# A change to a kernel

A Trainium2 kernel in raw Bass. Each change is traced through the code before it is run; then its result is given, and at the end why.

## The inputs

From the reference program:

~~~python
D_MODEL = 1024
BATCH = 1
SEQ = 1024
DEPTH = 1
D_MIX = D_MODEL
GROUP_WIDTH = D_MIX // 4
BLOCK_Q = 128
SB_HEADS = 4
SB_HEAD_DIM = GROUP_WIDTH // SB_HEADS
DA_HEADS = 4
DA_V_DIM = GROUP_WIDTH // DA_HEADS
DA_QK_DIM = DA_V_DIM // 2
DA_SUBLN_EPS = 1e-5
CONV_WIDTH = 3
RW_HEADS = 4
RW_HEAD_DIM = GROUP_WIDTH // RW_HEADS
RW_DECAY_RANK = 32
RW_A_RANK = 32
RW_GATE_RANK = 64
RW_LN_EPS = 64e-5
REL_BUCKETS = 32
REL_MAX_DIST = 128
N_EXPERTS = 16
N_EXPERT_GROUPS = 4
EXPERTS_PER_GROUP = N_EXPERTS // N_EXPERT_GROUPS
TOP_K = 2
D_EXPERT = 256
LN_EPS = 1e-5
DEEPNORM_ALPHA = (2 * DEPTH) ** 0.25
DEEPNORM_BETA = (8 * DEPTH) ** -0.25
SB_COLS = 3 * GROUP_WIDTH
DA_COLS = 3 * GROUP_WIDTH
SC_COLS = 3 * GROUP_WIDTH
RW_COLS = 3 * GROUP_WIDTH + RW_DECAY_RANK + RW_A_RANK + RW_GATE_RANK
P_IN = SB_COLS + DA_COLS + SC_COLS + RW_COLS
IN_SPLITS = [SB_COLS, SB_COLS + DA_COLS, SB_COLS + DA_COLS + SC_COLS]
kernel_name = 'hybrid_parallel_groups_grouped_moe'
~~~

The reference program's inputs, by name, type and shape:

~~~text
x: float32 [1, 1024, 1024]
w_in: float32 [1, 1024, 3200]
w_out: float32 [1, 1024, 1024]
da_lambda: float32 [1, 4, 32]
da_subln: float32 [1, 64]
sc_conv: float32 [1, 3, 256]
rw_mu: float32 [1, 896]
rw_vecs: float32 [1, 7, 256]
rw_w_up: float32 [1, 32, 256]
rw_a_up: float32 [1, 32, 256]
rw_g_up: float32 [1, 64, 256]
ln_gain: float32 [1, 2, 1024]
ln_bias: float32 [1, 2, 1024]
rel_bias: float32 [32, 4]
router_w: float32 [1024, 16]
router_b: float32 [16]
moe_w_in: float32 [1, 16, 1024, 512]
moe_w_down: float32 [1, 16, 256, 1024]
~~~

## The kernel

This version passes the check below. Parts that the changes do not touch are left out, as marked.

~~~python
import math
from contextlib import ExitStack
import numpy as np
import concourse.bass as bass
from concourse import mybir
F32 = mybir.dt.float32
I32 = mybir.dt.int32
ALU = mybir.AluOpType
ACT = mybir.ActivationFunctionType
AX = mybir.AxisListType
D, T, P = 1024, 1024, 128
KD = D // P
NT = T // P
GW = 256
HD = 64
RW_COLS = 3 * GW + 128
P_IN = 9 * GW + RW_COLS
NE, FE = 16, 256
EPG = 4
ALPHA = 2 ** 0.25
LAM_INIT = 0.8 - 0.6
DECAY = math.exp(-0.5)
NEG = -1e30
BLOCKS = NE + (2 * T - NE) // P
NBP = 32
SB0, DA0, SC0, RW0 = 0, 3 * GW, 6 * GW, 9 * GW
BUCKETS, MAX_DIST = 32, 128
LT5 = 3 * P
RW_SHARE = 1.0
IDENT, SU, UI, SL, ONES, BO, BM, M1, M1T, MB, NEGD, SCANM, NCST = 0, 1, 2, 3, 4, 5, 6, 7, 8, 9, 15, 16, 17
def constants():
    r = np.arange(P)
    row, col = r[:, None], r[None, :]
    c = np.zeros((P, NCST, P), np.float32)
    c[:, IDENT] = row == col
    c[:, SU] = row < col
    c[:, UI] = row <= col
    c[:, SL] = row > col
    c[:, ONES] = 1
    c[:, BO] = row // HD == col // HD
    c[:, BM] = (row // HD == col // HD) / HD
    def level(b):
        return (row // (2 * b) == col // (2 * b)) & (row // b % 2 == 1) & (col // b % 2 == 0)
    c[:, M1] = level(1)
    c[:, M1T] = level(1).T
    for n in range(6):
        c[:, MB + n] = level(2 << n)
    c[:, NEGD] = np.where(row > col, 0.0, NEG)
    c[:, SCANM] = np.broadcast_to(col != 0, (P, P))
    d = 2 * P - 1 - np.arange(LT5)
    n = np.maximum(d, 0)
    nf = np.maximum(n, 1).astype(np.float32)
    big = 16 + (np.log(nf / np.float32(16)) / np.float32(math.log(MAX_DIST / 16)) * np.float32(16)).astype(np.int32)
    bucket = np.where(n < 16, n, np.minimum(big, BUCKETS - 1))
    hot = np.zeros((BUCKETS + 1, LT5), np.float32)
    hot[bucket[d >= 0], np.nonzero(d >= 0)[0]] = 1
    hot[BUCKETS, d < 0] = NEG
    s = np.zeros((P, 64), np.float32)
    s[:, 0:NBP] = np.arange(NBP)
    s[0:32, 32] = -2.0
    s[32:, 32] = -1.0
    s[:, 33], s[:, 34], s[:, 35] = 64e-5, 1e-5, 1.0
    tok = (np.arange(NT)[None, :] * P + r[:, None]).astype(np.int32)
    return {"c_mats": c.reshape(P, NCST * P), "c_hot": hot, "c_small": s, "c_tok": tok}
def layer_kernel(nc, x, w_in, w_out, da_lambda, da_subln, sc_conv, rw_mu, rw_vecs, rw_w_up, rw_a_up, rw_g_up,
# ... lines 66 to 68 left out
    with ctx:
        ctx.enter_context(nc.allow_non_contiguous_dma("small parameter columns"))
        def sb(name, shape, dt=F32):
            return ctx.enter_context(nc.sbuf_tensor(name, shape, dt))
        def sem(name):
            return ctx.enter_context(nc.semaphore(name))
        bias_d = nc.dram_tensor("bias_d", [4, P * LT5], F32)
        x1_d = nc.dram_tensor("x1_d", [T, D], F32)
        y_d = nc.dram_tensor("y_d", [BLOCKS * P, D], F32)
        slot_d = nc.dram_tensor("slot_d", [NBP * P, 1], I32)
        cst = sb("cst", [P, NCST, P])
        small = sb("small", [P, 64])
# ... lines 81 to 93 left out
        stat = sb("stat", [P, 64])
        mixT = sb("mixT", [P, 8, T])
        qk = sb("qk", [P, 8, T])
        vt = sb("vt", [P, NT, 2 * GW])
# ... lines 98 to 101 left out
        def region(at, *dims):
            n = 1
            for d in dims:
                n *= d
            v = arena[:, at:at + n]
            if len(dims) == 2:
                return v.rearrange("p (a b) -> p a b", a=dims[0])
            if len(dims) == 3:
                return v.rearrange("p (a b c) -> p a b c", a=dims[0], b=dims[1])
            return v
        def C(i):
            return cst[:, i, :]
        pz = [ctx.enter_context(nc.psum_tensor(f"pz{i}", [P, 1024], F32)) for i in range(2)]
        pb = [ctx.enter_context(nc.psum_tensor(f"pb{i}", [P, 512], F32)) for i in range(4)]
        bank = [pz[0][:, 0:512], pz[0][:, 512:1024], pz[1][:, 0:512], pz[1][:, 512:1024]] + [b[:, :] for b in pb]
        names = """kk_scale ln_done rw_rstd da_rstd var_ready row_rstd mats_in consts zeroed x_turned xT_ready fill_done fill_evac mix_diff mixed low_exp low_ready aux_done aux_evac
            aux_devac conv_u conv_done sq_ready decay_ready decays bonus_ready rwe_done
            bias_up bias_rows bias_evac bias_st bias_far
            x_init rw_init mean_done centred squared var_done rw_out
            sb_z sb_soft sb_log sb_w da_z da_max da_prob da_attn at_t at_wT at_o at_evac
            da_sq da_ms da_done lam_prod lam_exp rw_fill rw_evac rw_copied rw_vevac
            wout_in op_done op_sum x1_ready x1_st x1_t x1_tev rl_done rl_ev route_exp route_sel cnt_done
            slot_zero slot_sc slot_in gather up_done exp_g gated h_t h_tev down_done y_ev xg_t xg_tev
            fin_ready out_st gb_in ids_ready vchain achain pchain""".split()
        S = {n: sem(n) for n in names}
        x_in = [sem(f"x_in{i}") for i in range(2)]
        w_arr = [sem(f"w_arr{i}") for i in range(4)]
        wv_in = sem("wv_in")
        t5_in = sem("t5_in")
        xr_in = [sem(f"xr_in{i}") for i in range(2)]
        wd_in = [sem(f"wd_in{i}") for i in range(2)]
        we_in = [sem(f"we_in{i}") for i in range(2)]
        xg_in = [sem(f"xg_in{i}") for i in range(2)]
        y_st = [sem(f"y_st{i}") for i in range(2)]
        yg_in = [sem(f"yg_in{i}") for i in range(2)]
        block = ctx.enter_context(nc.Block())
        xT = region(0, KD, T)
        wring = region(8192, 4, KD, P)
        xs = region(12288, 2, T)
        wv = region(12288, KD, 512)
        tiles = []
# ... lines 143 to 150 left out
        NTILE, V_AT = len(tiles), 13
        NFILL = 2 * NTILE + NT
        rw_order = [6, 2, 3, 0, 1, 4, 5]
        def fill_of(t):
            return 2 * t + (NT if t >= V_AT else 0)
# ... lines 156 to 167 left out
        NCONST = 17
# ... lines 169 to 174 left out
        KEYS = ["LT", "L", "RbT", "AkT", "RkT", "AkV"]
# ... lines 176 to 186 left out
        NRW = len(rw_fills)
# ... lines 188 to 191 left out
        def da_logits(it, m):
            i = items[it][1]
            c0 = 512 * (it % 2) if i < 4 else 0
            return pz[m][:, c0:c0 + (i + 1) * P]
        items = [("sb", i, hh) for i in range(NT) for hh in range(4)] + [("da", i, hh) for i in range(NT) for hh in range(4)]
        NI, NSB = len(items), len(items) // 2
        turn_at, halves = [], 0
        for _, i, _ in items:
            turn_at.append(halves)
            halves += 1 + i // 4
        def evacuator(g):
            return "act" if rw_fills[g][2] in ("Ta", "Tb", "Tk", "Tv", "AkV", "U", "Y") else "dve"
        evacs = {e: [sum(evacuator(f) == e for f in range(g + 1)) for g in range(NRW)] for e in ("act", "dve")}
        def rw_operands(g):
            m, h, key = rw_fills[g]
            lev = int(key[-1]) if key[-1].isdigit() else 0
            need = {"AkV": "AkT", "U": "XT5", "RP": "U", "NG": "U", "S0": "NG", "S1": "S0", "Y": "S0"}.get(key)
            if key[0] == "W":
                need = f"X{lev - 1}" if lev else "LT"
            elif key[0] == "X":
                need = f"W{lev}"
            return max(g - 2, at[m, h, need] if need else 0)
        def parts(it):
            return 1 + items[it][1] // 4
        def make_plan():
            lanes = {}
            HOP = 0.15
            def add(eng, step, cost, *deps):
                lanes.setdefault((eng, step[0]), []).append((step, cost, [d for d in deps if d]))
            def vec(n):
                return 0.06 + n / 960
            def sca(n):
                return 0.2 + n / 1200
# ... lines 225 to 298 left out
        x1 = region(0, NT, T)
        gb = qk[:, 0:4, :]
# ... lines 301 to 308 left out
        xg = [mixT[:, i, :] for i in range(2)]
        xgT = [mixT[:, 2 + i, :].rearrange("p (k t) -> p k t", k=KD) for i in range(2)]
        yb = [mixT[:, 4 + i, :] for i in range(2)]
        hb = [mixT[:, 6, i * 512:i * 512 + 256] for i in range(2)]
        eb = [mixT[:, 6, i * 512 + 256:i * 512 + 512] for i in range(2)]
        hTb = [mixT[:, 7, i * 256:(i + 1) * 256].rearrange("p (k t) -> p k t", k=2) for i in range(2)]
        slots = sb("slots", [P, 2, NT], I32)
        gates = sb("gates", [P, 2, NT])
        ids = sb("ids", [P, NBP], I32)
        slot_tok = sb("slot_tok", [P, NBP], I32)
        @block.sync
        def _(sp):
            const = S["consts"]
            sp.dma_start(cst[:, :, :], c_mats.rearrange("p (i c) -> p i c", c=P)).then_inc(S["mats_in"], 16)
            def load_w(t):
                if t >= 4:
                    sp.wait_ge(S["fill_done"], fill_of(t - 4) + 2)
                c0 = tiles[t][0]
                sp.dma_start(wring[:, t % 4], w_in[0, :, c0:c0 + P].rearrange("(k p) c -> p k c", p=P)).then_inc(w_arr[t % 4], 16)
            for i in range(NT):
# ... lines 329 to 331 left out
                if i < 4:
                    load_w(i)
            sp.dma_start(small[:, :], c_small).then_inc(const, 16)
            sp.dma_start(tok[:, :], c_tok).then_inc(const, 16)
            sp.dma_start(mu[:, :], rw_mu.rearrange("o (j p) -> p (o j)", p=P)).then_inc(const, 16)
# ... lines 337 to 349 left out
                sp.dma_start(subg[HD * h:HD * h + HD, :], da_subln.rearrange("o p -> p o")).then_inc(const, 16)
            sp.wait_ge(S["x_turned"], 16)
            sp.dma_start(wv[:, :, 0:GW], w_in[0, :, SB0 + 2 * GW:SB0 + 3 * GW].rearrange("(k p) c -> p k c", p=P)).then_inc(wv_in, 16)
            sp.dma_start(wv[:, :, GW:], w_in[0, :, DA0 + 2 * GW:DA0 + 3 * GW].rearrange("(k p) c -> p k c", p=P)).then_inc(wv_in, 16)
            for t in range(4, NTILE):
                if t == 6:
                    sp.wait_ge(S["bias_evac"], 4)
                    sp.dma_start(bias_d[:, :].rearrange("h (p m) -> p h m", p=P), brows).then_inc(S["bias_st"], 16)
                load_w(t)
            sp.wait_ge(S["bias_st"], 16)
            sp.wait_ge(S["fill_done"], 2 * V_AT + NT)
            for h in range(4):
                src = bass.AP(bias_d, h * P * LT5 + P - 1, [[LT5 - 1, P], [1, 2 * P]])
                sp.dma_start(t5[:, h, :], src).then_inc(t5_in, 16)
            sp.wait_ge(S["sb_z"], NSB)
            for n, g in enumerate((ln_gain, ln_bias)):
                for l in range(2):
                    sp.dma_start(gb[:, 2 * l + n, :], g[0, l, :].partition_broadcast(P)).then_inc(S["gb_in"], 16)
            sp.wait_ge(S["rw_out"], 1)
            sp.dma_start(wout, w_out[0].rearrange("(k p) n -> p k n", p=P)).then_inc(S["wout_in"], 16)
            sp.wait_ge(S["da_z"], 2 * (NI - NSB))
            for i in range(NT):
                if i >= 2:
                    sp.wait_ge(S["op_sum"], i - 1)
                sp.dma_start(xr[:, i % 2], x[0, i * P:(i + 1) * P, :]).then_inc(xr_in[i % 2], 16)
                if i >= 1:
                    sp.wait_ge(S["x1_ready"], i)
                    sp.dma_start(x1_d[(i - 1) * P:i * P, :], x1[:, i - 1, :]).then_inc(S["x1_st"], 16)
            sp.wait_ge(S["x1_ready"], NT)
            sp.dma_start(x1_d[(NT - 1) * P:, :], x1[:, NT - 1, :]).then_inc(S["x1_st"], 16)
            sp.wait_ge(S["ids_ready"], 1)
            for b in range(BLOCKS):
                e = sp.value_load(ids[0:1, b:b + 1], min_val=0, max_val=NE - 1)
                if b >= 2:
                    sp.wait_ge(S["up_done"], b - 1)
                sp.dma_start(weu[b % 2], moe_w_in[0, bass.ds(e, 1), :, :].rearrange("o (k p) n -> p (o k) n", p=P)).then_inc(we_in[b % 2], 16)
                if b >= 2:
                    sp.wait_ge(S["down_done"], b - 1)
                sp.dma_start(wed[b % 2], moe_w_down[0, bass.ds(e, 1), :, :].rearrange("o (k p) n -> p (o k) n", p=P)).then_inc(wd_in[b % 2], 16)
                if b >= 2:
                    sp.wait_ge(S["y_ev"], 2 * (b - 1))
                    sp.dma_start(y_d[(b - 2) * P:(b - 1) * P, :], yb[b % 2]).then_inc(y_st[b % 2], 16)
            for b in (BLOCKS - 2, BLOCKS - 1):
                sp.wait_ge(S["y_ev"], 2 * (b + 1))
                sp.dma_start(y_d[b * P:(b + 1) * P, :], yb[b % 2]).then_inc(y_st[b % 2], 16)
            for i in range(NT):
                sp.wait_ge(S["fin_ready"], i + 1)
                sp.dma_start(out[0, i * P:(i + 1) * P, :], x1[:, i, :]).then_inc(S["out_st"], 16)
            sp.wait_ge(S["out_st"], 16 * NT)
        @block.gpsimd
        def _(pool):
            pool.memset(rw[:, :, 0:1], 0.0)
            pool.memset(ids[:, :], 0).then_inc(S["zeroed"], 1)
            pool.wait_ge(S["zeroed"], 1)
            pool.dma_start(slot_d[:, :].rearrange("(b p) o -> p (b o)", p=P), ids[:, :]).then_inc(S["slot_zero"], 16)
            for m, s in enumerate(rw_order):
                pool.wait_ge(S["fill_evac"], 2 * (m + 1))
                if m >= 4:
                    pool.wait_ge(S["mixed"], m - 3)
                pool.tensor_tensor(mixT[:, m % 4, :], rw[:, s, 0:T], rw[:, s, 1:T + 1], ALU.subtract).then_inc(S["mix_diff"], 1)
            pool.wait_ge(S["fill_evac"], 26)
            for j in range(2):
                pool.tensor_tensor(sc[:, 2 + j, :], sc[:, 2 + j, :], sc[:, 4 + j, :], ALU.mult).then_inc(S["conv_u"], 1)
            for m in range(NT // 2):
                for h in range(2):
                    pool.wait_ge(S["rw_evac"], evacs["dve"][at[m, h, "L"]])
                    idb = C(IDENT).unsqueeze(1).to_broadcast([P, 4, P])
                    cb = cbs[h]
                    pool.tensor_tensor(cb["X"], cb["X"], idb, ALU.add)
                    pool.tensor_tensor(cb["XT"], cb["LT"], C(M1T).unsqueeze(1).to_broadcast([P, 4, P]), ALU.mult).then_inc(S["pchain"], 1)
                    pool.wait_ge(S["pchain"], 2 * m + h + 1)
                    pool.tensor_tensor(cb["XT"], cb["XT"], idb, ALU.add).then_inc(S["rw_init"], 1)
            pool.wait_ge(S["ids_ready"], 1)
            pool.wait_ge(S["slot_zero"], 16)
            for i in range(NT):
                for s in range(2):
                    pool.indirect_dma_start(slot_d[:, :], bass.IndirectOffsetOnAxis(ap=slots[:, s, i:i + 1], axis=0),
                                            tok[:, i:i + 1], None).then_inc(S["slot_sc"], 16)
            pool.wait_ge(S["slot_sc"], 16 * 2 * NT)
            pool.dma_start(slot_tok[:, :], slot_d[:, :].rearrange("(b p) o -> p (b o)", p=P)).then_inc(S["slot_in"], 16)
            pool.wait_ge(S["slot_in"], 16)
            pool.wait_ge(S["x1_st"], 16 * NT)
            for b in range(BLOCKS):
                if b >= 2:
                    pool.wait_ge(S["xg_t"], b - 1)
                pool.indirect_dma_start(xg[b % 2], None, x1_d[:, :],
                                        bass.IndirectOffsetOnAxis(ap=slot_tok[:, b:b + 1], axis=0)).then_inc(xg_in[b % 2], 16)
            nst = [(BLOCKS + 1) // 2, BLOCKS // 2]
            for i in range(2):
                pool.wait_ge(y_st[i], 16 * nst[i])
            for i in range(NT):
                if i >= 2:
                    pool.wait_ge(S["fin_ready"], i - 1)
                for s in range(2):
                    pool.indirect_dma_start(mixT[:, 2 * (i % 2) + s, :], None, y_d[:, :],
                                            bass.IndirectOffsetOnAxis(ap=slots[:, s, i:i + 1], axis=0)).then_inc(yg_in[i % 2], 16)
        @block.scalar
        def _(act):
            nc.scalar.preload_act_table_set("natural_log_exp_and_others")
            A = nc.scalar.activation
            act.wait_ge(S["consts"], 16 * NCONST)
            act.wait_ge(S["lam_prod"], 1)
            A(lam[:, 2:4], lam[:, 0:2], ACT.Exp).then_inc(S["lam_exp"], 1)
            def evac(n):
                kind, t, half = fills[n]
                act.wait_ge(S["fill_done"], n + 1)
                src = bank[4 + n % 4]
                if kind == "v":
                    A(vt[:, t, :], src, ACT.Copy).then_inc(S["fill_evac"], 1)
                else:
                    if t == V_AT and half == 0:
                        act.wait_ge(S["bias_st"], 16)
                    if n == NFILL - 8:
                        act.wait_ge(S["rwe_done"], 1)
                    A(tiles[t][1][:, half * 512:(half + 1) * 512], src, ACT.Copy, scale=tiles[t][2]).then_inc(S["fill_evac"], 1)
            for n in range(NFILL):
                evac(n)
                if n == 15:
                    act.wait_ge(S["mixed"], 1)
                    A(rw[0:32, 6, 1:T + 1], rw[0:32, 6, 1:T + 1], ACT.Exp, scale=-2.0)
                    A(rw[64:128, 6, 1:T + 1], rw[64:128, 6, 1:T + 1], ACT.Exp, scale=-1.0).then_inc(S["low_exp"], 1)
                if n == 18:
                    act.wait_ge(S["mixed"], 7)
                    for a in range(12):
# ... lines 474 to 476 left out
                        if what < 2:
                            A(dst, bank[a % 4], ACT.Exp, bias=stat[:, 2 * what + j:2 * what + j + 1], scale=-1.0).then_inc(S["aux_evac"], 1)
                        else:
                            A(dst, bank[a % 4], ACT.Copy).then_inc(S["aux_evac"], 1)
                if n == 29:
                    act.wait_ge(S["aux_devac"], 4)
                    A(S2, S2, ACT.Ln).then_inc(S["ln_done"], 1)
                    act.wait_ge(S["ln_done"], 1)
                    A(S2, S2, ACT.Exp, scale=-0.5).then_inc(S["kk_scale"], 1)
                if n == 28:
                    act.wait_ge(S["decay_ready"], 1)
# ... lines 488 to 493 left out
            def soft(it):
                n, p = (items[it][1] + 1) * P, it % 2
                act.wait_ge(S["sb_z"], it + 1)
                if it >= 2:
                    act.wait_ge(S["sb_log"], it - 1)
                A(bufE[p][:, 0:n], pz[p][:, 0:n], ACT.Abs).then_inc(S["achain"], 1)
                links[0] += 2
                act.wait_ge(S["achain"], links[0] - 1)
                A(bufE[p][:, 0:n], bufE[p][:, 0:n], ACT.Exp, scale=-1.0).then_inc(S["achain"], 1)
                act.wait_ge(S["achain"], links[0])
                A(bufE[p][:, 0:n], bufE[p][:, 0:n], ACT.Ln, bias=1.0).then_inc(S["sb_soft"], 1)
            def probs(it, m):
                _, i, _ = items[it]
                n, p = (i + 1) * P, it % 2
                act.wait_ge(S["da_max"], 2 * (it - NSB) + m + 1)
                act.wait_ge(S["at_t"], turn_at[it - 1])
                A((bufS, bufE)[m][p][:, 0:n], da_logits(it, m), ACT.Exp, bias=stat[:, 16 + 4 * p + m:17 + 4 * p + m],
                  accum_out=stat[:, 18 + 4 * p + m:19 + 4 * p + m]).then_inc(S["da_prob"], 1)
            def turned_act(it, part):
                i, p = items[it][1], it % 2
                act.wait_ge(S["at_t"], turn_at[it] + part + 1)
                if it >= 2:
                    act.wait_ge(S["at_o"], it - 1)
                k0, k1 = 4 * part, min(i + 1, 4 * part + 4)
                A(bufT[p][:, k0:k1, :], bank[4][:, 0:(k1 - k0) * P].rearrange("p (k t) -> p k t", t=P), ACT.Copy).then_inc(S["at_wT"], 1)
# ... lines 519 to 534 left out
            def rw_norm_act():
                for q in range(4):
                    j, half = q // 2, q % 2
                    act.wait_ge(S["centred"], q + 1)
                    A(S1[:, j, half * 512:(half + 1) * 512], rV[:, j, half * 512:(half + 1) * 512], ACT.Square).then_inc(S["squared"], 1)
                for q in range(4):
                    j, half = q // 2, q % 2
                    act.wait_ge(S["var_done"], q + 1)
                    a = A(S2[:, j, half * 512:(half + 1) * 512], bank[6 + q % 2], ACT.Ln, bias=small[:, 33:34])
                    a.then_inc(S["rw_vevac"], 1)
                act.wait_ge(S["rw_vevac"], 4)
                A(S2, S2, ACT.Exp, scale=-0.5).then_inc(S["rw_rstd"], 1)
# ... lines 547 to 569 left out
            act.wait_ge(S["ln_done"], 2)
            A(PT2, PT2, ACT.Exp, scale=-0.5).then_inc(S["da_rstd"], 1)
            def row_scale(n):
                act.wait_ge(S["var_ready"], n + 1)
                A(stat[:, 14:15], stat[:, 13:14], ACT.Ln, bias=small[:, 34:35]).then_inc(S["ln_done"], 1)
                act.wait_ge(S["ln_done"], n + 3)
                A(stat[:, 14:15], stat[:, 14:15], ACT.Exp, scale=-0.5).then_inc(S["row_rstd"], 1)
            row_scale(0)
            for i in range(NT):
# ... lines 579 to 586 left out
                act.wait_ge(S["rl_done"], i + 1)
                A(rl[:, i, :], bank[6][:, 0:NE], ACT.Exp, scale=-1.0).then_inc(S["rl_ev"], 1)
            def xg_copy(b):
                act.wait_ge(S["xg_t"], b + 1)
                if b >= 2:
                    act.wait_ge(S["up_done"], b - 1)
                for c in range(2):
                    a = A(xgT[b % 2][:, 4 * c:4 * c + 4, :], bank[c].rearrange("p (k t) -> p k t", t=P), ACT.Copy)
                a.then_inc(S["xg_tev"], 1)
            def gate_exp(b):
                act.wait_ge(S["up_done"], b + 1)
                A(eb[b % 2], bank[4 + b % 2][:, 0:FE], ACT.Exp, scale=-1.0).then_inc(S["exp_g"], 1)
            act.wait_ge(S["ids_ready"], 1)
            xg_copy(0)
            for b in range(BLOCKS):
                gate_exp(b)
                if b + 1 < BLOCKS:
                    xg_copy(b + 1)
                act.wait_ge(S["h_t"], b + 1)
                A(hTb[b % 2], bank[6][:, 0:FE].rearrange("p (k t) -> p k t", t=P), ACT.Copy).then_inc(S["h_tev"], 1)
                act.wait_ge(S["down_done"], b + 1)
                if b >= 2:
                    act.wait_ge(y_st[b % 2], 16 * (b // 2))
                A(yb[b % 2][:, 0:512], bank[2], ACT.Copy).then_inc(S["y_ev"], 1)
            for i in range(NT):
                row_scale(NT + i)
        @block.vector
        def _(v):
            V = nc.vector
            chain = [0]
            def link(ins):
                chain[0] += 1
                ins.then_inc(S["vchain"], 1)
                v.wait_ge(S["vchain"], chain[0])
            TT, TS, STT = V.tensor_tensor, V.tensor_scalar, V.scalar_tensor_tensor
            def sigmoid(a):
                link(TS(a, a, 1.0, None, ALU.add))
                return V.reciprocal(a, a)
# ... lines 625 to 629 left out
            link(V.memset(bias_l, 1.0))
            V.tensor_copy(bias_l[0:BUCKETS], relb[:, :].unsqueeze(2).to_broadcast([BUCKETS, 4, P])).then_inc(S["bias_up"], 1)
            link(TT(lp[:, 0:3:2, :], lp[:, 0:3:2, :], lp[:, 1:4:2, :], ALU.mult))
            V.tensor_reduce(lam[:, 0:2], lp[:, 0:3:2, :], AX.X, ALU.add).then_inc(S["lam_prod"], 1)
# ... lines 634 to 710 left out
            def bc(i):
                return C(i).unsqueeze(1).to_broadcast([P, 4, P])
# ... lines 713 to 779 left out
            def logits(it, m):
                _, i, hh = items[it]
                n, p = (i + 1) * P, it % 2
                near = min(n, 2 * P)
                z = da_logits(it, m)
                if it == NSB and m == 0:
                    v.wait_ge(t5_in, 64)
                v.wait_ge(S["da_z"], 2 * (it - NSB) + m + 1)
                link(TT(z[:, n - near:n], z[:, n - near:n], t5[:, hh, 2 * P - near:2 * P], ALU.add))
                V.tensor_reduce(stat[:, 16 + 4 * p + m:17 + 4 * p + m], z, AX.X, ALU.max, negate=True).then_inc(S["da_max"], 1)
            def combine(it, step):
                _, i, hh = items[it]
                n, p = (i + 1) * P, it % 2
                r = stat[:, 40 + 4 * p:44 + 4 * p]
                if step == "c1":
                    v.wait_ge(S["da_prob"], 2 * (it - NSB) + 2)
                    link(V.reciprocal(r[:, 0:2], stat[:, 18 + 4 * p:20 + 4 * p]))
                    link(TT(r[:, 2:3], r[:, 1:2], lam[:, 4:5], ALU.mult))
                    link(TS(bufS[p][:, 0:n], bufS[p][:, 0:n], r[:, 0:1], None, ALU.mult))
                else:
                    STT(bufS[p][:, 0:n], bufE[p][:, 0:n], r[:, 2:3], bufS[p][:, 0:n], ALU.mult, ALU.add).then_inc(S["da_attn"], 1)
# ... lines 801 to 824 left out
            def norm(s, dst, l):
                norms[0] += 1
                bn = stat[:, 0:12].rearrange("p (c k) -> p c k", k=6)
                for c in range(2):
                    last = V.bn_stats(bn[:, c, :], s[:, c * 512:(c + 1) * 512])
                link(last)
                V.bn_aggr(stat[:, 12:14], bn).then_inc(S["var_ready"], 1)
                v.wait_ge(S["row_rstd"], norms[0])
                link(TS(s, s, stat[:, 12:13], stat[:, 14:15], ALU.subtract, ALU.mult))
                link(TT(s, s, gb[:, 2 * l, :], ALU.mult))
                return TT(dst, s, gb[:, 2 * l + 1, :], ALU.add)
# ... lines 836 to 845 left out
            def r3(n):
                return rt[:, n * 128:(n + 1) * 128].rearrange("p (i e) -> p i e", i=NT)
# ... lines 848 to 863 left out
            def ranks(val, rank, n):
                for j in range(EPG):
                    last = V.memset(rank[:, :, j], float(EPG - 1 - j))
                link(last)
                for a in range(EPG):
                    for b in range(a + 1, EPG):
                        link(TT(cmp_[:, 0:n], val[:, :, a], val[:, :, b], ALU.is_ge))
                        TT(rank[:, :, b], rank[:, :, b], cmp_[:, 0:n], ALU.add)
                        link(TT(rank[:, :, a], rank[:, :, a], cmp_[:, 0:n], ALU.subtract))
# ... lines 873 to 911 left out
            eh = mixT[:, 7, 0:NBP * NE].rearrange("p (b e) -> p b e", b=NBP)
            v.wait_ge(S["op_done"], NT)
            link(TT(eh, small[:, 0:NBP].unsqueeze(2).to_broadcast([P, NBP, NE]), ends.unsqueeze(1).to_broadcast([P, NBP, NE]), ALU.is_ge))
            ef = rt2[:, 416:448]
            link(V.tensor_reduce(ef, eh, AX.X, ALU.add))
            link(TS(ef, ef, float(NE - 1), None, ALU.min))
            v.wait_ge(S["slot_zero"], 16)
            V.tensor_copy(ids[:, :], ef).then_inc(S["ids_ready"], 1)
            def gated(b):
                v.wait_ge(S["exp_g"], b + 1)
                g, e, h = bank[4 + b % 2], eb[b % 2], hb[b % 2]
                if b >= 2:
                    v.wait_ge(S["h_t"], b - 1)
                link(sigmoid(e))
                link(TT(e, e, g[:, 0:FE], ALU.mult))
                TT(h, e, g[:, FE:2 * FE], ALU.mult).then_inc(S["gated"], 1)
            gated(0)
            for b in range(BLOCKS):
                if b + 1 < BLOCKS:
                    gated(b + 1)
                v.wait_ge(S["down_done"], b + 1)
                if b >= 2:
                    v.wait_ge(y_st[b % 2], 16 * (b // 2))
                V.tensor_copy(yb[b % 2][:, 512:1024], bank[3]).then_inc(S["y_ev"], 1)
            for i in range(NT):
                v.wait_ge(yg_in[i % 2], 32 * (i // 2 + 1))
                ya, yb2 = mixT[:, 2 * (i % 2), :], mixT[:, 2 * (i % 2) + 1, :]
                s = x1[:, i, :]
                link(TS(s, s, ALPHA, None, ALU.mult))
                link(TS(ya, ya, gates[:, 0, i:i + 1], None, ALU.mult))
                link(STT(ya, yb2, gates[:, 1, i:i + 1], ya, ALU.mult, ALU.add))
                link(TT(s, s, ya, ALU.add))
                norm(s, s, 1).then_inc(S["fin_ready"], 1)
        @block.tensor
        def _(pe):
            MM = nc.tensor.matmul
            def turn(o, i):
                return nc.tensor.transpose(o, i, C(IDENT))
            pe.wait_ge(S["mats_in"], 16)
# ... lines 951 to 1075 left out
            def sb_scores(it):
                _, i, hh = items[it]
                h, j, n, p = hh % 2, hh // 2, (i + 1) * P, it % 2
                if it >= 2:
                    pe.wait_ge(S["sb_log"], it - 1)
                lo = HD * h
                for c in range(0, n, 512):
                    e = min(n, c + 512)
                    last = MM(pz[p][:, c:e], qk[lo:lo + HD, j, i * P:(i + 1) * P], qk[lo:lo + HD, 2 + j, c:e], start=True, stop=True)
                last.then_inc(S["sb_z"], 1)
# ... lines 1086 to 1111 left out
            def values(it, part):
                kind, i, hh = items[it]
                h, p = hh % 2, it % 2
                lo, v0 = HD * h, (GW if kind == "da" else 0) + hh * HD
                pe.wait_ge(S["at_wT"], turn_at[it] + part + 1)
                if part == 0 and it >= 4:
                    pe.wait_ge(S["at_evac"], it - 3)
                for k in range(4 * part, min(i + 1, 4 * part + 4)):
                    last = MM(bank[5][lo:lo + HD, (it % 4) * P:(it % 4 + 1) * P], vt[:, k, v0:v0 + HD], bufT[p][:, k, :], start=k == 0, stop=k == i)
                if part == i // 4:
                    last.then_inc(S["at_o"], 1)
# ... lines 1123 to 1131 left out
            def project(i):
                if i >= 2:
                    pe.wait_ge(S["op_sum"], i - 1)
                for c in range(2):
                    for k in range(8):
                        last = MM(pz[i % 2][:, c * 512:(c + 1) * 512], mixT[:, k, i * P:(i + 1) * P], wout[:, k, c * 512:(c + 1) * 512], start=k == 0, stop=k == 7)
                last.then_inc(S["op_done"], 1)
# ... lines 1139 to 1161 left out
            def gather_turn(b):
                pe.wait_ge(xg_in[b % 2], 16 * (b // 2 + 1))
                if b >= 1:
                    pe.wait_ge(S["xg_tev"], b)
                for k in range(KD):
                    last = turn(bank[k // 4][:, (k % 4) * P:(k % 4 + 1) * P], xg[b % 2][:, k * P:(k + 1) * P])
                last.then_inc(S["xg_t"], 1)
            def up(b):
                pe.wait_ge(S["xg_tev"], b + 1)
                pe.wait_ge(we_in[b % 2], 16 * (b // 2 + 1))
                if b >= 2:
                    pe.wait_ge(S["gated"], b - 1)
                for k in range(KD):
                    last = MM(bank[4 + b % 2], xgT[b % 2][:, k, :], weu[b % 2][:, k, :], start=k == 0, stop=k == KD - 1)
                last.then_inc(S["up_done"], 1)
            def down(b):
                pe.wait_ge(S["gated"], b + 1)
                if b >= 1:
                    pe.wait_ge(S["h_tev"], b)
                for k in range(2):
                    last = turn(bank[6][:, k * P:(k + 1) * P], hb[b % 2][:, k * P:(k + 1) * P])
                last.then_inc(S["h_t"], 1)
                pe.wait_ge(S["h_tev"], b + 1)
                pe.wait_ge(wd_in[b % 2], 16 * (b // 2 + 1))
                if b >= 1:
                    pe.wait_ge(S["y_ev"], 2 * b)
                for c in range(2):
                    for k in range(2):
                        last = MM(bank[2 + c], hTb[b % 2][:, k, :], wed[b % 2][:, k, c * 512:(c + 1) * 512], start=k == 0, stop=k == 1)
                last.then_inc(S["down_done"], 1)
            pe.wait_ge(S["ids_ready"], 1)
            gather_turn(0)
            up(0)
            for b in range(BLOCKS):
                if b + 1 < BLOCKS:
                    gather_turn(b + 1)
                    up(b + 1)
                down(b)
_INS = ['x', 'w_in', 'w_out', 'da_lambda', 'da_subln', 'sc_conv', 'rw_mu', 'rw_vecs', 'rw_w_up', 'rw_a_up', 'rw_g_up',
        'ln_gain', 'ln_bias', 'rel_bias', 'router_w', 'router_b', 'moe_w_in', 'moe_w_down']
def kernel(**inputs):
    import concourse.bacc as _bacc
    from concourse.bass_utils import run_bass_kernel_spmd as _run
    nc = _bacc.Bacc("TRN2", target_bir_lowering=False, num_devices=1)
    arrays, args = {}, []
    values = {n: np.ascontiguousarray(inputs[n]) for n in _INS}
    values.update(constants())
    for name, a in values.items():
        arrays[f"in_{name}"] = a
        args.append(nc.dram_tensor(f"in_{name}", a.shape, mybir.dt.from_np(a.dtype), kind="ExternalInput").ap())
    args.append(nc.dram_tensor("out_0", (1, T, D), F32, kind="ExternalOutput").ap())
    layer_kernel(nc, *args)
    r = _run(nc, [arrays], core_ids=[0])
    return r.results[0]["out_0"]
~~~

## The check

Each version is built for the chip and then run in the instruction-level simulator with its race detector on. The run must end, and the outputs must be finite and agree with the reference within bounds. A version can fail by a data race, a semaphore race, a deadlock, NaN or inf, wrong values, a read of memory that it has not written, or a refusal by the build. The simulator fills memory that was never written with NaN and refuses most reads of bytes that still belong to an earlier tile. The race detector takes semaphore waits and drains, with what follows from them, as order. Queue order serves between TensorE's matmuls and transposes, except in the row-tile case below; on another engine it does not order a compute instruction's write after an earlier compute instruction's read, whatever the distance. It also counts as data races, when nothing orders them, two engines on one PSUM bank and 32-partition quadrant, reads included; two matmuls from different row tiles of one tiling mode into one bank and quadrant; and two Pool instructions in which different Q7 cores both read or both write the same 16 partitions, the cores being counted from each operand's start partition. A wait on an engine's compute instruction covers its earlier compute instructions. Most reads of SBUF or PSUM bytes last written under another tensor's name are refused, padding included.

## Change 1, to the kernel above

~~~diff
--- before.py
+++ after.py
@@ -1,5 +1,5 @@
 import math
-from contextlib import ExitStack
+from contextlib import ExitStack, nullcontext
 import numpy as np
 import concourse.bass as bass
 from concourse import mybir
@@ -26,7 +26,7 @@
 SB0, DA0, SC0, RW0 = 0, 3 * GW, 6 * GW, 9 * GW
 BUCKETS, MAX_DIST = 32, 128
 LT5 = 3 * P
-RW_SHARE = 1.0
+RW_SHARE = 0.9
 IDENT, SU, UI, SL, ONES, BO, BM, M1, M1T, MB, NEGD, SCANM, NCST = 0, 1, 2, 3, 4, 5, 6, 7, 8, 9, 15, 16, 17
 def constants():
     r = np.arange(P)
@@ -122,7 +122,7 @@
             da_sq da_ms da_done lam_prod lam_exp rw_fill rw_evac rw_copied rw_vevac
             wout_in op_done op_sum x1_ready x1_st x1_t x1_tev rl_done rl_ev route_exp route_sel cnt_done
             slot_zero slot_sc slot_in gather up_done exp_g gated h_t h_tev down_done y_ev xg_t xg_tev
-            fin_ready out_st gb_in ids_ready vchain achain pchain""".split()
+            y_scaled fin_stat fin_norm fin_gain fin_ready out_st gb_in ids_ready vchain achain pchain""".split()
         S = {n: sem(n) for n in names}
         x_in = [sem(f"x_in{i}") for i in range(2)]
         w_arr = [sem(f"w_arr{i}") for i in range(4)]
@@ -133,7 +133,7 @@
         we_in = [sem(f"we_in{i}") for i in range(2)]
         xg_in = [sem(f"xg_in{i}") for i in range(2)]
         y_st = [sem(f"y_st{i}") for i in range(2)]
-        yg_in = [sem(f"yg_in{i}") for i in range(2)]
+        yg_in = [sem(f"yg_in{i}") for i in range(4)]
         block = ctx.enter_context(nc.Block())
         xT = region(0, KD, T)
         wring = region(8192, 4, KD, P)
@@ -316,6 +316,14 @@
         gates = sb("gates", [P, 2, NT])
         ids = sb("ids", [P, NBP], I32)
         slot_tok = sb("slot_tok", [P, NBP], I32)
+        def used_blocks(eng):
+            return eng.value_load(ids[0:1, NBP - 1:NBP], min_val=NE, max_val=BLOCKS)
+        def when_used(eng, used, b):
+            return eng.If(used > b) if b >= NE else nullcontext()
+        def sum_bufs(i):
+            return mixT[:, 2 * (i % 4), :], mixT[:, 2 * (i % 4) + 1, :]
+        def fin_stat(i):
+            return [stat[:, 48 + 4 * (i % 4) + k:49 + 4 * (i % 4) + k] for k in range(4)]
         @block.sync
         def _(sp):
             const = S["consts"]
@@ -377,21 +385,33 @@
                     sp.dma_start(x1_d[(i - 1) * P:i * P, :], x1[:, i - 1, :]).then_inc(S["x1_st"], 16)
             sp.wait_ge(S["x1_ready"], NT)
             sp.dma_start(x1_d[(NT - 1) * P:, :], x1[:, NT - 1, :]).then_inc(S["x1_st"], 16)
-            sp.wait_ge(S["ids_ready"], 1)
-            for b in range(BLOCKS):
-                e = sp.value_load(ids[0:1, b:b + 1], min_val=0, max_val=NE - 1)
+            def load_up(b, e):
                 if b >= 2:
                     sp.wait_ge(S["up_done"], b - 1)
                 sp.dma_start(weu[b % 2], moe_w_in[0, bass.ds(e, 1), :, :].rearrange("o (k p) n -> p (o k) n", p=P)).then_inc(we_in[b % 2], 16)
+            def load_down(b, e):
                 if b >= 2:
                     sp.wait_ge(S["down_done"], b - 1)
                 sp.dma_start(wed[b % 2], moe_w_down[0, bass.ds(e, 1), :, :].rearrange("o (k p) n -> p (o k) n", p=P)).then_inc(wd_in[b % 2], 16)
-                if b >= 2:
-                    sp.wait_ge(S["y_ev"], 2 * (b - 1))
-                    sp.dma_start(y_d[(b - 2) * P:(b - 1) * P, :], yb[b % 2]).then_inc(y_st[b % 2], 16)
-            for b in (BLOCKS - 2, BLOCKS - 1):
+            def store_y(b):
                 sp.wait_ge(S["y_ev"], 2 * (b + 1))
                 sp.dma_start(y_d[b * P:(b + 1) * P, :], yb[b % 2]).then_inc(y_st[b % 2], 16)
+            sp.wait_ge(S["op_done"], NT)
+            load_up(0, 0)
+            load_down(0, 0)
+            sp.wait_ge(S["ids_ready"], 1)
+            used = used_blocks(sp)
+            for b in range(1, BLOCKS):
+                with when_used(sp, used, b):
+                    e = sp.value_load(ids[0:1, b:b + 1], min_val=0, max_val=NE - 1)
+                    load_up(b, e)
+                    load_down(b, e)
+                if b >= 2:
+                    with when_used(sp, used, b - 2):
+                        store_y(b - 2)
+            for b in (BLOCKS - 2, BLOCKS - 1):
+                with when_used(sp, used, b):
+                    store_y(b)
             for i in range(NT):
                 sp.wait_ge(S["fin_ready"], i + 1)
                 sp.dma_start(out[0, i * P:(i + 1) * P, :], x1[:, i, :]).then_inc(S["out_st"], 16)
@@ -429,20 +449,29 @@
             pool.dma_start(slot_tok[:, :], slot_d[:, :].rearrange("(b p) o -> p (b o)", p=P)).then_inc(S["slot_in"], 16)
             pool.wait_ge(S["slot_in"], 16)
             pool.wait_ge(S["x1_st"], 16 * NT)
+            used = used_blocks(pool)
             for b in range(BLOCKS):
-                if b >= 2:
-                    pool.wait_ge(S["xg_t"], b - 1)
-                pool.indirect_dma_start(xg[b % 2], None, x1_d[:, :],
-                                        bass.IndirectOffsetOnAxis(ap=slot_tok[:, b:b + 1], axis=0)).then_inc(xg_in[b % 2], 16)
-            nst = [(BLOCKS + 1) // 2, BLOCKS // 2]
-            for i in range(2):
-                pool.wait_ge(y_st[i], 16 * nst[i])
+                with when_used(pool, used, b):
+                    if b >= 2:
+                        pool.wait_ge(S["xg_t"], b - 1)
+                    pool.indirect_dma_start(xg[b % 2], None, x1_d[:, :],
+                                            bass.IndirectOffsetOnAxis(ap=slot_tok[:, b:b + 1], axis=0)).then_inc(xg_in[b % 2], 16)
+            for b in range(NE - 2, BLOCKS):
+                with when_used(pool, used, b):
+                    pool.wait_ge(y_st[b % 2], 16 * (b // 2 + 1))
+            def token_rows(i):
+                if i >= 4:
+                    pool.wait_ge(S["fin_stat"], i - 3)
+                for s in range(2):
+                    pool.indirect_dma_start(sum_bufs(i)[s], None, y_d[:, :],
+                                            bass.IndirectOffsetOnAxis(ap=slots[:, s, i:i + 1], axis=0)).then_inc(yg_in[i % 4], 16)
+            for i in range(4):
+                token_rows(i)
             for i in range(NT):
-                if i >= 2:
-                    pool.wait_ge(S["fin_ready"], i - 1)
-                for s in range(2):
-                    pool.indirect_dma_start(mixT[:, 2 * (i % 2) + s, :], None, y_d[:, :],
-                                            bass.IndirectOffsetOnAxis(ap=slots[:, s, i:i + 1], axis=0)).then_inc(yg_in[i % 2], 16)
+                if i + 4 < NT:
+                    token_rows(i + 4)
+                pool.wait_ge(S["fin_gain"], i + 1)
+                pool.tensor_tensor(x1[:, i, :], x1[:, i, :], gb[:, 3, :], ALU.add).then_inc(S["fin_ready"], 1)
         @block.scalar
         def _(act):
             nc.scalar.preload_act_table_set("natural_log_exp_and_others")
@@ -597,19 +626,41 @@
                 act.wait_ge(S["up_done"], b + 1)
                 A(eb[b % 2], bank[4 + b % 2][:, 0:FE], ACT.Exp, scale=-1.0).then_inc(S["exp_g"], 1)
             act.wait_ge(S["ids_ready"], 1)
+            used = used_blocks(act)
             xg_copy(0)
             for b in range(BLOCKS):
-                gate_exp(b)
+                with when_used(act, used, b):
+                    gate_exp(b)
                 if b + 1 < BLOCKS:
-                    xg_copy(b + 1)
-                act.wait_ge(S["h_t"], b + 1)
-                A(hTb[b % 2], bank[6][:, 0:FE].rearrange("p (k t) -> p k t", t=P), ACT.Copy).then_inc(S["h_tev"], 1)
-                act.wait_ge(S["down_done"], b + 1)
-                if b >= 2:
-                    act.wait_ge(y_st[b % 2], 16 * (b // 2))
-                A(yb[b % 2][:, 0:512], bank[2], ACT.Copy).then_inc(S["y_ev"], 1)
+                    with when_used(act, used, b + 1):
+                        xg_copy(b + 1)
+                with when_used(act, used, b):
+                    act.wait_ge(S["h_t"], b + 1)
+                    A(hTb[b % 2], bank[6][:, 0:FE].rearrange("p (k t) -> p k t", t=P), ACT.Copy).then_inc(S["h_tev"], 1)
+                    act.wait_ge(S["down_done"], b + 1)
+                    if b >= 2:
+                        act.wait_ge(y_st[b % 2], 16 * (b // 2))
+                    A(yb[b % 2][:, 0:512], bank[2], ACT.Copy).then_inc(S["y_ev"], 1)
+            def scale_rows(i):
+                act.wait_ge(yg_in[i % 4], 32 * (i // 4 + 1))
+                ya, _ = sum_bufs(i)
+                A(ya, ya, ACT.Copy, scale=gates[:, 0, i:i + 1]).then_inc(S["y_scaled"], 1)
+            def normalise(i):
+                mean, var, minus, rstd = fin_stat(i)
+                act.wait_ge(S["fin_stat"], i + 1)
+                A(rstd, var, ACT.Ln, bias=small[:, 34:35]).then_inc(S["achain"], 1)
+                act.wait_ge(S["achain"], links[0] + 1)
+                A(rstd, rstd, ACT.Exp, scale=-0.5).then_inc(S["achain"], 1)
+                act.wait_ge(S["achain"], links[0] + 2)
+                A(var, minus, ACT.Copy, scale=rstd).then_inc(S["achain"], 1)
+                links[0] += 3
+                act.wait_ge(S["achain"], links[0])
+                A(x1[:, i, :], x1[:, i, :], ACT.Identity, bias=var, scale=rstd).then_inc(S["fin_norm"], 1)
+            scale_rows(0)
             for i in range(NT):
-                row_scale(NT + i)
+                if i + 1 < NT:
+                    scale_rows(i + 1)
+                normalise(i)
         @block.vector
         def _(v):
             V = nc.vector
@@ -915,6 +966,7 @@
             ef = rt2[:, 416:448]
             link(V.tensor_reduce(ef, eh, AX.X, ALU.add))
             link(TS(ef, ef, float(NE - 1), None, ALU.min))
+            link(V.tensor_copy(ef[:, NBP - 1:NBP], ends[:, NE - 1:NE]))
             v.wait_ge(S["slot_zero"], 16)
             V.tensor_copy(ids[:, :], ef).then_inc(S["ids_ready"], 1)
             def gated(b):
@@ -925,23 +977,36 @@
                 link(sigmoid(e))
                 link(TT(e, e, g[:, 0:FE], ALU.mult))
                 TT(h, e, g[:, FE:2 * FE], ALU.mult).then_inc(S["gated"], 1)
+            used = used_blocks(v)
             gated(0)
             for b in range(BLOCKS):
                 if b + 1 < BLOCKS:
-                    gated(b + 1)
-                v.wait_ge(S["down_done"], b + 1)
-                if b >= 2:
-                    v.wait_ge(y_st[b % 2], 16 * (b // 2))
-                V.tensor_copy(yb[b % 2][:, 512:1024], bank[3]).then_inc(S["y_ev"], 1)
+                    with when_used(v, used, b + 1):
+                        gated(b + 1)
+                with when_used(v, used, b):
+                    v.wait_ge(S["down_done"], b + 1)
+                    if b >= 2:
+                        v.wait_ge(y_st[b % 2], 16 * (b // 2))
+                    V.tensor_copy(yb[b % 2][:, 512:1024], bank[3]).then_inc(S["y_ev"], 1)
+            def gain(i):
+                v.wait_ge(S["fin_norm"], i + 1)
+                TT(x1[:, i, :], x1[:, i, :], gb[:, 2, :], ALU.mult).then_inc(S["fin_gain"], 1)
             for i in range(NT):
-                v.wait_ge(yg_in[i % 2], 32 * (i // 2 + 1))
-                ya, yb2 = mixT[:, 2 * (i % 2), :], mixT[:, 2 * (i % 2) + 1, :]
+                v.wait_ge(S["y_scaled"], i + 1)
+                ya, yb2 = sum_bufs(i)
                 s = x1[:, i, :]
-                link(TS(s, s, ALPHA, None, ALU.mult))
-                link(TS(ya, ya, gates[:, 0, i:i + 1], None, ALU.mult))
                 link(STT(ya, yb2, gates[:, 1, i:i + 1], ya, ALU.mult, ALU.add))
-                link(TT(s, s, ya, ALU.add))
-                norm(s, s, 1).then_inc(S["fin_ready"], 1)
+                link(STT(s, s, ALPHA, ya, ALU.mult, ALU.add))
+                bn = stat[:, 0:12].rearrange("p (c k) -> p c k", k=6)
+                for c in range(2):
+                    last = V.bn_stats(bn[:, c, :], s[:, c * 512:(c + 1) * 512])
+                link(last)
+                mean, _, minus, _ = fin_stat(i)
+                link(V.bn_aggr(stat[:, 48 + 4 * (i % 4):50 + 4 * (i % 4)], bn))
+                TS(minus, mean, -1.0, None, ALU.mult).then_inc(S["fin_stat"], 1)
+                if i >= 1:
+                    gain(i - 1)
+            gain(NT - 1)
         @block.tensor
         def _(pe):
             MM = nc.tensor.matmul
@@ -1190,13 +1255,16 @@
                         last = MM(bank[2 + c], hTb[b % 2][:, k, :], wed[b % 2][:, k, c * 512:(c + 1) * 512], start=k == 0, stop=k == 1)
                 last.then_inc(S["down_done"], 1)
             pe.wait_ge(S["ids_ready"], 1)
+            used = used_blocks(pe)
             gather_turn(0)
             up(0)
             for b in range(BLOCKS):
                 if b + 1 < BLOCKS:
-                    gather_turn(b + 1)
-                    up(b + 1)
-                down(b)
+                    with when_used(pe, used, b + 1):
+                        gather_turn(b + 1)
+                        up(b + 1)
+                with when_used(pe, used, b):
+                    down(b)
 _INS = ['x', 'w_in', 'w_out', 'da_lambda', 'da_subln', 'sc_conv', 'rw_mu', 'rw_vecs', 'rw_w_up', 'rw_a_up', 'rw_g_up',
         'ln_gain', 'ln_bias', 'rel_bias', 'router_w', 'router_b', 'moe_w_in', 'moe_w_down']
 def kernel(**inputs):
~~~

### Trace

1. Hunks in order.
   - Import of `nullcontext`.
   - `RW_SHARE` 1.0 to 0.9, read only by left-out planning lines.
   - New semaphores `y_scaled fin_stat fin_norm fin_gain`; `yg_in` grows to 4.
   - Helpers `used_blocks` (reads `ids[0:1, 31:32]`), `when_used`, `sum_bufs` (8 `mixT` rows), `fin_stat(i)` (`stat` columns 48 to 63).
   - SP: the block 0 load moves before `ids_ready`; later loads and stores go under `If`.
   - Pool: conditional gathers and `y_st` waits, four-deep `token_rows`, and the final add.
   - ACT: conditional expert work, `scale_rows`, `normalise`.
   - DVE: the used count goes into `ids` column 31; conditional `gated` and evacuation; new final loop.
   - PE: conditional gather, up and down.

2. Block bounds. `BLOCKS = 16 + 2032 // 128 = 31`, so blocks are 0 to 30 and `ids` column 31 is not a block id. 2048 assignments need at least 16 blocks of 128, so `min_val=NE` holds, and `max_val=31` is the worst case. The count comes from `ends[:, NE - 1:NE]` after the linked min; the linked copy precedes `V.tensor_copy(ids[:, :], ef)`. SP, Pool, ACT and PE each wait on `ids_ready` before `used_blocks`. DVE loads `used` after its own write of `ids` with no printed wait between them. Whether `value_load` orders that itself is not shown.

3. Does `load_up(0, 0)` hold the right expert and a free buffer? Block 0 belongs to expert 0 if that expert has any token, likely with about 128 expected. The buffers `weu` and `wed` are placed in left-out lines, so overlap with router buffers cannot be judged. The wait moved from `ids_ready` to `op_done` at 8. This stays a possible race only.

4. SP trips. At b=1, `load_up(1, e)` has no buffer wait; at b=2, `up_done` at 1, then `store_y(0)` on `y_ev` at 2. At b=20 with `used`=24, the waits are 19 and the store is of block 18. At b=24 and 25 loads are skipped and stores of blocks 22 and 23 run; after that both bodies are skipped. The absolute thresholds inside taken bodies match because the taken blocks are a prefix. This closes for SP.

5. Pool: `for b in range(NE - 2, BLOCKS)` waits 16 * (b // 2 + 1) for each used b from 14. At `used`=24, b=22 and 23 both ask 192, and each parity has had 12 stores. The thresholds are reachable.

6. PE and ACT counts under the conditions. `xg_t`, `xg_tev`, `up_done`, `h_t`, `h_tev`, `down_done` and `y_ev` advance once (or twice for `y_ev`) per used block, and each wait stands in the same condition or names an earlier block. At `used`=24, the trip b=23 skips block 24's gather and up, then runs `down(23)`. `links[0]` on ACT is not touched in `gate_exp` or `xg_copy`, so `achain` keeps its count.

7. DVE counter in the conditional body. `link` reads `chain[0] += 1`, then `ins.then_inc(S["vchain"], 1)`, then `v.wait_ge(S["vchain"], chain[0])`. `chain[0]` is a Python counter advanced when the kernel is built, whichever way the `If` goes at run time. How many links does `gated(b)` hold? `sigmoid` does `link(TS(...))`; `link(sigmoid(e))` links the reciprocal; `link(TT(e, e, g...))` is the third. So there are 3 per block.

8. Run it with `used`=24. Let K be `chain[0]` before `gated(0)`. Blocks 0 to 15 are unconditional: value K+48, and counter K+48. Blocks 16 to 23 are taken: value K+72, matching every threshold. Blocks 24 to 30 are skipped: 7 × 3 = 21 increments never happen, yet the counter reaches K+93.

9. Is there any repair of the count after the loop? The first link there is `link(STT(ya, yb2, gates[:, 1, i:i + 1], ya, ...))` at i=0. It raises `vchain` to K+73, and DVE then waits for K+94. Every printed increment of `vchain` comes from DVE's own `link`, and DVE is stopped in that wait. No line in an else branch adds the missing 21, and `when_used` returns a bare `If`. The queue stays there for ever.

10. Could `used` be 31, so that nothing is skipped? That needs the sum of rounded-up counts to hit the bound: with 2048 assignments, 15 surplus blocks require every expert's count to be 1 modulo 128 (16 + 2032 = 2048, exactly). Spread routing gives about 24, so some block is skipped. The deficit is then at least 3.

11. What follows the stop: `fin_stat` never rises, so `normalise(0)` waits on ACT; `fin_norm` stays 0, so `fin_gain` and `fin_ready` stay 0; Pool stops in `token_rows(4)` on `fin_stat` at 1; SP stops on `fin_ready` at 1.

12. Final stage, briefly, for earlier faults. `token_rows(3)` writes `mixT` rows 6 and 7, where `hb`, `eb` and `hTb` were; the `y_st` waits follow `y_ev`, hence `down_done` and the reads of those rows. `token_rows(4)` waits `fin_stat` at 1, after the linked STT that read slot 0. `stat` slot 0 is rewritten at i=4, after `gain(0)` waited for `fin_norm` at 1 in trip i=1. Columns 48 to 63 fit `[P, 64]` and clear column 47. The Pool add has only SBUF operands. The Trainium skill's ScalarE page lists identity and copy among cheap functions in every set, so `ACT.Identity` needs no other set.

13. The in-place STT on `x1` overwrites rows that SP stores to `x1_d`. It waits `y_scaled`, which follows `yg_in`, issued by Pool after `x1_st` at 128. The store is ordered before the write.

14. Weighing. The `vchain` deficit is met on every schedule as soon as one block is skipped, which nearly any routing gives. The early block 0 load, the DVE `value_load` and the altered plan rest on unseen lines and are only possible faults. The forecast is a hang: DVE waits on `vchain` at the first linked STT of the final sum.

Verdict before the run: it deadlocks (chance of passing: 4 in 100).

### Result

The version failed with a data race.

~~~text
RaceCondition: Single-core race (core 0)
READ(ids) without proper synchronization with prior op WRITE(ids) which is DVE instruction #1001, but this READ is only synchronized with DVE instructions through #1000.
Prior Instruction I-5152 : DVE TensorCopy wait:S[slot_zero]>=16 out=[dt.int32@ids_set:[[32, 128], [1, 32]]] in=[dt.float32@arena_set+9376:[[16384, 128], [1, 32]]]  update:S[ids_ready]++1
Current Instruction I-5154 : DVE TensorLoad out=[R[DVE_tmp_load_ids_5153]] in=[dt.int32@ids_set+31:[[32, 1], [1, 1]]] 
~~~

## Trying a fix

Step 2 found the missing wait: I-5154 reads `ids` column 31, while I-5152, DVE #1001, is covered only through #1000. A wait on `ids_ready` at 1 supplies the order. Steps 8 and 9 found the `vchain` shortfall behind it; the tail needs its own counter.

~~~diff
--- before.py
+++ after.py
@@ -123,5 +123,5 @@
             wout_in op_done op_sum x1_ready x1_st x1_t x1_tev rl_done rl_ev route_exp route_sel cnt_done
             slot_zero slot_sc slot_in gather up_done exp_g gated h_t h_tev down_done y_ev xg_t xg_tev
-            y_scaled fin_stat fin_norm fin_gain fin_ready out_st gb_in ids_ready vchain achain pchain""".split()
+            y_scaled fin_stat fin_norm fin_gain fin_ready out_st gb_in ids_ready vchain vtail achain pchain""".split()
         S = {n: sem(n) for n in names}
         x_in = [sem(f"x_in{i}") for i in range(2)]
@@ -665,9 +665,9 @@
         def _(v):
             V = nc.vector
-            chain = [0]
+            chain = [0, "vchain"]
             def link(ins):
                 chain[0] += 1
-                ins.then_inc(S["vchain"], 1)
-                v.wait_ge(S["vchain"], chain[0])
+                ins.then_inc(S[chain[1]], 1)
+                v.wait_ge(S[chain[1]], chain[0])
             TT, TS, STT = V.tensor_tensor, V.tensor_scalar, V.scalar_tensor_tensor
             def sigmoid(a):
@@ -978,4 +978,5 @@
                 link(TT(e, e, g[:, 0:FE], ALU.mult))
                 TT(h, e, g[:, FE:2 * FE], ALU.mult).then_inc(S["gated"], 1)
+            v.wait_ge(S["ids_ready"], 1)
             used = used_blocks(v)
             gated(0)
@@ -989,4 +990,5 @@
                         v.wait_ge(y_st[b % 2], 16 * (b // 2))
                     V.tensor_copy(yb[b % 2][:, 512:1024], bank[3]).then_inc(S["y_ev"], 1)
+            chain[:] = [0, "vtail"]
             def gain(i):
                 v.wait_ge(S["fin_norm"], i + 1)
~~~

The `ids_ready` wait covers the whole copy before DVE loads column 31. Taken blocks are a prefix, so `vchain` matches inside the loop; after it, `vtail` counts unconditional links from 0, whichever blocks were skipped. One semaphore is added. The early block 0 load may still overlap buffers placed in left-out lines, and the changed `RW_SHARE` plan is unseen; the printed final stage otherwise closes, so a pass is likelier. Chance of passing: 77 in 100.

The patched version passed the check.

The run confirms that the patched version passes in the simulator; it was not run on a chip. The `ids_ready` wait cures the reported race and adds only the order that the load needs. The `vtail` counter answers the shortfall of steps 7 to 9, but no run tested that hunk alone. The conditional blocks and the new final stage are kept. The run reported no fault from the early block 0 load or the changed plan, though the left-out lines behind both stay unseen.

## Why change 1 failed

The deciding rule comes from the message: a register load needs a wait or a drain that covers the write it reads, even on the same queue. `slot_zero` orders the earlier DMA, not this load after the write. Before the change the printed DVE code loaded no register from `ids`; SP did, after `sp.wait_ge(S["ids_ready"], 1)`.

A chip would likely be harmed (not run). The Trainium skill's VectorE page says a same-engine read after write without a wait can be stale. Its PSUM page says the sequencer waits only for dispatch of earlier instructions. That this register load would be stale is inferred from the two. A stale read could return the 0 from `pool.memset(ids[:, :], 0)`. DVE would then skip every conditional block while other engines wait on it.

The trace in hindsight. Step 2 reached the place but left the point at "Whether `value_load` orders that itself is not shown", and step 14 wrongly put it among faults that "rest on unseen lines": the write, the load and the lack of a wait are all printed. The forecast of a hang therefore missed the race, which the run met first. The printed lines pointed further: SP, Pool, ACT and PE all wait on `ids_ready` before the load, and DVE's dependent instructions go through `link`.

The `vchain` deficit of steps 7 to 9 follows from the code, but it lies after this read, and no run shows it.

Step 10 gives a false condition for 31 blocks. Counts all 1 modulo 128 would need 2032 to be a multiple of 128, and it is 15.875 times 128. Thirty-one blocks need padding of 31 × 128 − 2048 = 1920, which several distributions give.

To carry over. When a change makes VectorE read a buffer that it has just written, by a register load or otherwise, look for an order before the read that covers the write: a wait on the write's increment or on that of a later compute instruction of the engine, a drain, or what follows from such waits and drains. Queue order on VectorE is not that order.
